# A change to a kernel

A Trainium2 kernel in raw Bass. Each change is traced through the code before it is run; then its result is given, and at the end why.

## The inputs

From the reference program:

~~~python
D_MODEL = 1024
BATCH = 1
SEQ = 1024
DEPTH = 2
DEC_BATCH = 8
DEC_SEQ = 8
PAST_LEN = 1024
PAGE_SIZE = 128
N_META = 16
N_MIXERS = 2
N_POOL_LAYERS = (DEPTH + 1) // 2
N_MLA_LAYERS = DEPTH // 2
POOL_WINDOWS = (2, 4, 8, 16)
N_POOL_GROUPS = len(POOL_WINDOWS)
POOL_GROUP = D_MODEL // N_POOL_GROUPS
POOL_STATE = max(POOL_WINDOWS) - 1
N_HEADS = 8
QK_NOPE = 128
QK_ROPE = 64
V_HEAD = 128
Q_LORA = D_MODEL // 2
KV_LORA = D_MODEL // 4
KV_ROW = KV_LORA + QK_ROPE
ROPE_THETA = 10000.0
SOFTMAX_SCALE = (QK_NOPE + QK_ROPE) ** -0.5
Q_BLOCK = 128
D_FF = -(-(8 * D_MODEL) // (3 * 256)) * 256
ALPHA = (2 * DEPTH) ** 0.25
BETA = (8 * DEPTH) ** -0.25
LN_EPS = 1e-5
RMS_EPS = 1e-6
NEG_INF = -1e30
kernel_name = "hybrid_pool_mla_deepnorm_step"
~~~

## The kernel

This version passes the check below. Parts that the changes do not touch are left out, as marked.

~~~python
from contextlib import ExitStack
import concourse.bass as bass
from concourse import mybir
F32 = mybir.dt.float32
F32R = mybir.dt.float32r
BF16 = mybir.dt.bfloat16
I32 = mybir.dt.int32
ALU = mybir.AluOpType
ACT = mybir.ActivationFunctionType
AX_X = mybir.AxisListType.X
AX_XY = mybir.AxisListType.XY
P = 128
D = 1024
DC = D // P
SEQ = 1024
META = 16
NSEQ = 8
NEW = 8
NS = NSEQ * NEW
PAST = 1024
PAGE = 128
NPAGE = PAST // PAGE
KEYS = SEQ + META
TOK = KEYS + NS
NT = 9
TAIL = META + NS
# ... lines 27 to 30 left out
H = 8
NOPE = 128
ROPE = 64
HALF = ROPE // 2
VH = 128
QL = 512
QC = QL // P
KVL = 256
KC = KVL // P
ROW = KVL + ROPE
# ... lines 41 to 45 left out
LN_EPS = 1e-5
RMS_EPS = 1e-6
# ... lines 48 to 67 stand in the diff
    return slice(t * P, t * P + rows(t))
def hybrid_trunk(nc, a):
    ctx = ExitStack()
    with ctx:
        BASE = 16512
        def place(name, shape, dt, offset):
            return nc.alloc_sbuf_tensor_at(name, shape, dt, offset=BASE + offset)
        def run_of(start, *specs):
            made, at = [], start
            for name, shape, dt in specs:
                made.append(place(name, shape, dt, at))
                n = 2 if dt == BF16 else 4
                for k in shape[1:]:
                    n *= k
                at += (n + 31) // 32 * 32
            assert at + BASE <= 229368, (specs[-1][0], at)
# ... lines 84 to 97 stand in the diff
        XH_AT = NT * D * 4
        XL_AT = XH_AT + DC * TOK * 4
# ... lines 100 to 103 left out
        (HH, HL, SG, HF), FFN_END = run_of(
            FFN_H,
            ("HH", [P, 2, TOK], F32R), ("HL", [P, 2, TOK], F32R),
            ("SG", [P, 2, TW], F32), ("HF", [P, 2, TW], F32))
        (PW, PLT, ST, BC, BP, BM, B8, BS, PSC, CST), _ = run_of(
            FFN_H,
            ("PW", [P, NG, 2, GC], F32), ("PLT", [P, 2, DC, P], F32), ("ST", [P, D], F32),
            ("BC", [P, NG, P], F32), ("BP", [P, NG, P], F32), ("BM", [P, NG, P], F32),
            ("B8", [P, NG, TAIL], F32), ("BS", [P, NG, TAIL], F32), ("PSC", [P, NG, GC], F32),
            ("CST", [P, P + NEW], F32))
        (WKH, WKL, WDH2, WDL2), _ = run_of(
            FFN_END, ("WKH", [P, DC, ROW], F32R), ("WKL", [P, DC, ROW], F32R),
            ("WDH2", [P, D], F32R), ("WDL2", [P, D], F32R))
        WKRAW = place("WKRAW", [P, DC, ROW], F32, FFN_END + DC * ROW * 4)
        (WQH, WQL, KVR, CQ, JUNK, GKV, GQ, SS, SR, KT1, KT2), LATENT_END = run_of(
            FREE,
            ("WQH", [P, DC, QL], F32R), ("WQL", [P, DC, QL], F32R),
            ("KVR", [P, 2, ROW + ROPE], F32), ("CQ", [P, 2, QL], F32), ("JUNK", [P, QL], F32),
            ("GKV", [P, KVL], F32), ("GQ", [P, QL], F32), ("SS", [P, 2, 2], F32), ("SR", [P, 2, 2], F32),
# ... lines 123 to 167 stand in the diff
            for x in sems:
                eng.sem_inc(x, 1)
        def slot(s):
            return s % 3
# ... lines 172 to 177 left out
        s_gb, s_bs, s_mv, s_sd, s_rs, s_xn, s_lp, s_lv, s_xr, s_tr, s_xh, s_xl = [sem(n) for n in (
# ... lines 179 to 191 left out
        m_kmm, m_qmm, m_cp, m_sq, m_sd, m_ri = (sem("m_kmm"), sem("m_qmm"), sem("m_cp"), sem("m_sq"),
                                                sem("m_sd"), sem("m_ri"))
        m_nrm, m_rt, m_ro, m_dup, m_tr, m_eva, m_evd = (sem("m_nrm"), sem("m_rt"), sem("m_ro"), sem("m_dup"),
                                                        sem("m_tr"), sem("m_eva"), sem("m_evd"))
        q_w, q_mm, q_cp, q_rt, q_ro, q_tr, q_ev, q_t8, q_e8 = [sem(n) for n in (
            "q_w", "q_mm", "q_cp", "q_rt", "q_ro", "q_tr", "q_ev", "q_t8", "q_e8")]
        h_w, h_wo = [sem("h_w0"), sem("h_w1")], [sem("h_wo0"), sem("h_wo1")]
        h_fill, h_fa, h_fd, h_qh, h_ql, h_kr, h_init, h_z = [sem(n) for n in (
            "h_fill", "h_fa", "h_fd", "h_qh", "h_ql", "h_kr", "h_init", "h_z")]
# ... lines 201 to 206 stand in the diff
            "c_pt", "c_w", "c_wo", "c_qs", "c_x", "c_xa", "c_xd", "c_s", "c_mx",
            "c_ex", "c_sm", "c_ri")]
        c_t, c_pv, c_oe, c_to, c_ot, c_ov, c_oo, c_wm, c_z, c_nh, c_nl, c_kn, c_ii = [sem(n) for n in (
# ... lines 210 to 214 left out
        ORDER = ((7, 8, 6, 0, 5, 1, 4, 2, 3), (0, 7, 8, 6, 3, 5, 1, 4, 2))
        NQ = len(ORDER[0])
        UNITS = [(h, q) for h in range(H) for q in ORDER[h % 2]]
        NU = len(UNITS)
# ... lines 219 to 255 left out
        for h_, q_ in UNITS:
# ... lines 257 to 261 left out
        def projection(h):
            return ([("q", h, k) for k in range(3)] + [("k", h, k) for k in range(3)] + [("t", h, 0)]
                    + [("v", h, k) for k in range(3)] + [("l", h, 0)])
        def output(h):
            return [("o", h, k) for k in range(2 * (NT - 1))]
        SIDE = projection(0)
# ... lines 268 to 293 stand in the diff
            return sum(1 for x in SIDE_DVE if x <= f)
        def wait_side(eng, f):
            if f in SIDE_DVE:
                eng.wait_ge(h_fd, dve_sides(f))
            else:
                eng.wait_ge(h_fa, act_sides(f))
# ... lines 300 to 303 left out
        def evacuate_side(eng, copy, f, low):
# ... lines 305 to 307 left out
            src = ps[:, b, :]
            eng.wait_ge(h_fill, f + 1)
            if kind in "qk":
# ... lines 311 to 313 left out
                if not low:
                    return copy(high[:, s, lo:hi], src[:, 0:hi - lo], scale)
                eng.wait_ge(h_fa, act_sides(f))
# ... lines 317 to 323 stand in the diff
                return copy(VT[0:META, NCH - 1, s, :], ps[0:META, b, 0:VH])
            if kind == "l":
# ... lines 326 to 337 left out
        def evacuate_pages(eng, copy, s, k):
            eng.wait_ge(c_x, 6 * s + k + 1)
            c, ks = k % 3, slice(512 * (k // 3), 512 * (k // 3) + 512)
            if c < 2:
                return copy(CT[:, c, ks], ps[:, k % 2, :])
            return copy(CPT[:, ks], ps[:, k % 2, :])
        def ln_vector(k):
            return LN_VECTOR[k]
# ... lines 346 to 357 left out
        def ln_deviation(act, k, t, r, m):
            act.wait_ge(s_mv, NT * k + t + 1)
            act.activation(SD[0:r, m:m + 1], MV[0:r, m, 1:2], ACT.Sqrt, bias=EPS[0:r, :]).then_inc(s_sd, 1)
        def ln_rows(act, k, t, r, m):
            act.wait_ge(s_rs, 2 * (NT * k + t + 1))
            row = XR[0:r, bass.ds(t, 1), :].rearrange("p o n -> p (o n)")
            act.activation(row, row, ACT.Identity, bias=NM[0:r, m:m + 1], scale=RS[0:r, m:m + 1]).then_inc(s_xn, 1)
        def ln_high(act, copy, k, t):
            r = rows(t)
            act.wait_ge(s_tr, NT * k + t + 1)
            b = ln_bank(k, t)
            copy(XH[:, :, cols(t)], ps[:, b:b + 2, :].rearrange("p a (c n) -> p (a c) n", n=P)[:, :, 0:r]
                 ).then_inc(s_xh, 1)
        def scaled_rows(act, copy, k, t):
            r = rows(t)
            act.wait_ge(s_tr, NT * k + t + 1)
            copy(XR[0:r, t, :], XR[0:r, t, :], ALPHA).then_inc(s_xr, 1)
# ... lines 375 to 381 stand in the diff
                scaled_rows(act, copy, k, t - LN_LAG[k])
# ... lines 383 to 386 left out
        def _(sp):
# ... lines 388 to 424 left out
            def ffn_loads(l):
# ... lines 426 to 429 left out
                for m in (0, 1):
# ... lines 431 to 437 stand in the diff
                sp.wait_ge(f_dlo[l], 1)
# ... lines 439 to 477 left out
            def head_weights(h):
                if h >= 2:
                    sp.wait_ge(h_fill, SIDE.index(("l", h - 2, 0)) + 1)
                s = h % 2
                sp.dma_start(WUQ[:, s], a["mla_w_uq"][0, :, h, 0:NOPE].rearrange("(c p) e -> p c e", p=P)
                             ).then_inc(h_w[s], 16)
                sp.dma_start(WUK[:, :, s, :], a["mla_w_uk"][0, :, h, :].rearrange("(c p) e -> p c e", p=P)
                             ).then_inc(h_w[s], 16)
# ... lines 486 to 497 stand in the diff
                head_weights(h)
# ... lines 499 to 536 stand in the diff
                if t < NT - 1:
                    sp.dma_start(a["o_y_prompt"][0, t * P:(t + 1) * P, :], XR[:, t, :]).then_inc(s_y, 16)
                else:
                    sp.dma_start(a["o_y_sample"].rearrange("s t d -> (s t) d"), XR[META:TAIL, t, :]).then_inc(s_y, 16)
# ... lines 541 to 545 left out
        def _(pe):
            start_at_one(pe, f_dmm[0], f_dmm[1], c_pv)
            def split_product(out, w, x, start, stop):
                pe.matmul(out, w[0], x[0], start=start, stop=False)
                pe.matmul(out, w[0], x[1], start=False, stop=False)
                return pe.matmul(out, w[1], x[0], start=False, stop=stop)
# ... lines 552 to 653 left out
            def swiglu(l):
# ... lines 655 to 669 left out
                if l == 0:
                    for t in range(NT - LN_LAG[1], 6):
# ... lines 672 to 682 stand in the diff
                        ln_transposes(2, 5)
                ins.then_inc(c_wm, 1)
# ... lines 685 to 769 left out
            def side(f):
# ... lines 771 to 795 left out
                elif kind == "l":
                    wait_side(pe, SIDE.index(("t", h, 0)))
# ... lines 798 to 812 stand in the diff
                s, n = h % 2, unit_q(q)[2]
                qc, r = unit_rows(q)
                mask_at = n - unit_q(q)[1]
                ks = slice(lo, hi)
# ... lines 817 to 890 left out
            def page_unit(s, k, b):
                c, half = k % 3, k // 3
                first = c * P if c < KC else ROW - P
# ... lines 894 to 900 stand in the diff
                if half == 0:
                    pe.wait_ge(c_xa, 1 + 3 * s + 2)
                    pe.wait_ge(c_xd, 1 + 3 * s + 1)
# ... lines 904 to 919 left out
            def probability_transposes(s):
# ... lines 921 to 925 left out
                pe.transpose(ps[:, 6, 3 * P:4 * P], PS[:, PAST:PAST + P], IDF[:]).then_inc(c_t, 1)
            def sample_outputs(s, b, between=None):
                pe.wait_ge(c_tt, 1 + 2 * s + 2)
                pe.wait_ge(c_oe, 1 + s)
                for k in range(NPAGE + 1):
# ... lines 931 to 937 stand in the diff
                        between(3 + k // 3)
                ins.then_inc(c_pv, 1)
# ... lines 940 to 949 left out
            def sample_step(s):
# ... lines 951 to 959 left out
                else:
                    sample_outputs(s - 1, slot(s - 1), lambda unit: page_unit(s + 1, unit, slot(s + 1)))
                page_unit(s + 1, 5, slot(s + 1))
# ... lines 963 to 991 stand in the diff
                ln_transposes(2, t)
            swiglu(1)
        @block.scalar
        def _(act):
# ... lines 996 to 1043 left out
            def swiglu(l):
                if l == 0:
# ... lines 1046 to 1053 left out
                    silu_and_split(l, 2, True)
                    split_down(l, 2)
# ... lines 1056 to 1063 stand in the diff
                    ln_deviation(act, 2, NT - 1, TAIL, NT - 1)
                    ln_rows(act, 2, NT - 1, TAIL, NT - 1)
# ... lines 1066 to 1080 left out
                copy(WDH2[:], RAWD[:]).then_inc(f_dhi[l], 1)
# ... lines 1082 to 1087 stand in the diff
                        latent_high(LATENT_HIGH.index(t))
            swiglu(0)
# ... lines 1090 to 1190 left out
            def sample_queries(s, b):
# ... lines 1192 to 1196 left out
                copy(QPQ[ROPE:P, b, :].rearrange("p (a n) -> p a n", a=2),
                     QPS[:, s].rearrange("p h t -> p (h t)").rearrange("p (a n) -> p a n", a=1
                     ).to_broadcast([ROPE, 2, NS])).then_inc(c_qs, 1)
            def latents_high(s, half, b):
                if half == 0:
                    act.wait_ge(c_pg[b], 16 * NPAGE * (s // 3 + 1))
# ... lines 1203 to 1209 stand in the diff
            def sample_probabilities(s, b):
                act.wait_ge(c_mx, 3 * s + 3)
                act.activation(PS[:, 0:PAST], bank2(2, P), ACT.Exp, bias=SMX[:, b, 2:3],
                               accum_out=SSM[:, b, 0:1]).then_inc(c_ex, 1)
# ... lines 1214 to 1238 left out
            def norm_rows(tiles):
                for t in tiles:
                    ln_deviation(act, 2, t, P, t)
                for t in tiles:
                    ln_rows(act, 2, t, P, t)
# ... lines 1244 to 1251 left out
            for s in (NSEQ - 2, NSEQ - 1):
# ... lines 1253 to 1257 left out
                sample_rows(s, slot(s))
# ... lines 1259 to 1265 stand in the diff
            start_at_one(dve, c_xd, c_tt, c_ot)
# ... lines 1267 to 1269 left out
            def ln_statistics(k, t, r, m):
# ... lines 1271 to 1280 left out
            def ln_scales(k, t, r, m):
                one = slice(m, m + 1)
                dve.wait_ge(s_sd, NT * k + t + 1)
                dve.reciprocal(RS[0:r, one], SD[0:r, one]).then_inc(s_rs, 1)
                dve.wait_ge(s_rs, 2 * (NT * k + t) + 1)
                dve.tensor_scalar(NM[0:r, one], MV[0:r, m, 0:1], RS[0:r, one], -1.0, ALU.mult, ALU.mult
                                  ).then_inc(s_rs, 1)
            def ln_gain(k, t):
                r = rows(t)
                first = sum(len(ln_vector(j)) for j in range(k)) + ln_vector(k).index(t)
                dve.wait_ge(s_gb, 32 * (k + 1))
                dve.wait_ge(s_xn, NT * k + t + 1)
# ... lines 1293 to 1298 stand in the diff
                b = ln_bank(k, t)
                dve.tensor_tensor(XL[:, :, cols(t)],
                                  ps[:, b:b + 2, :].rearrange("p a (c n) -> p (a c) n", n=P)[:, :, 0:r],
                                  XH[:, :, cols(t)].bitcast(F32), ALU.subtract).then_inc(s_xl, 1)
            def ln_step(k, t, row_ready, add):
                if t < NT:
# ... lines 1305 to 1314 stand in the diff
            dve.memset(EPR[:], RMS_EPS).then_inc(s_eps, 1)
# ... lines 1316 to 1371 left out
            def swiglu(l):
# ... lines 1373 to 1391 left out
                hidden_unit(l, NF - 1, False, 0)
# ... lines 1393 to 1398 stand in the diff
                    if l == 0 and t in LATENT_LOW:
# ... lines 1400 to 1443 left out
            def copy(out, in_, scale=1.0):
                if scale == 1.0:
                    return dve.tensor_copy(out, in_)
                return dve.tensor_scalar(out, in_, scale, None, ALU.mult)
# ... lines 1448 to 1450 left out
            def side_dve(f):
                if f in SIDE_DVE:
                    evacuate_side(dve, copy, f, True).then_inc(h_fd, 1)
# ... lines 1454 to 1463 left out
            def reciprocals(u):
                m, r = u % (2 * NQ), unit_q(UNITS[u][1])[1]
                dve.wait_ge(h_ex, ex_count(u))
                if extra(u):
                    dve.tensor_tensor(SM[:, m, 2:3], SM[:, m, 0:1], SM[:, m, 1:2], ALU.add).then_inc(h_sm, 1)
                    dve.wait_ge(h_sm, extras(u))
                    dve.reciprocal(RI[:, m:m + 1], SM[:, m, 2:3]).then_inc(h_ri, 1)
                else:
                    dve.reciprocal(RI[0:r, m:m + 1], SM[0:r, m, 0:1]).then_inc(h_ri, 1)
            def output_columns(u):
# ... lines 1474 to 1481 stand in the diff
            maxima(0)
# ... lines 1483 to 1500 left out
            def sample_maxima(s, b):
                dve.wait_ge(c_s, s + 1)
# ... lines 1503 to 1512 stand in the diff
                dve.wait_ge(c_tm, 1 + 2 * s + 1)
                dve.tensor_tensor(PST[:, 0:NPAGE, NS:2 * NS],
                                  ps[:, 4:6, :].rearrange("p a (k n) -> p (a k) n", n=P)[:, :, 0:NS],
                                  PST[:, 0:NPAGE, 0:NS].bitcast(F32), ALU.subtract).then_inc(c_tt, 1)
                dve.wait_ge(c_tm, 1 + 2 * s + 2)
                dve.tensor_tensor(PST[:, NPAGE, NS:2 * NS], ps[:, 6, 3 * P:3 * P + NS],
                                  PST[:, NPAGE, 0:NS].bitcast(F32), ALU.subtract).then_inc(c_tt, 1)
            def sample_columns(s):
                dve.wait_ge(c_to, s + 1)
                dve.tensor_copy(OLT[:, :, :, s, :].rearrange("p c h t -> p (c h) t"),
                                ps[:, 6, KVL:KVL + KC * NS].rearrange("p (c t) -> p c t", t=NEW)).then_inc(c_ot, 1)
            def sample_step(s):
                if s > 0:
                    probabilities_low(s - 1)
                evacuate_pages(dve, copy, s + 1, 1).then_inc(c_xd, 1)
                sample_maxima(s, slot(s))
# ... lines 1529 to 1535 stand in the diff
                    for t in ([0] if s == 0 else (1, 2, 3)):
# ... lines 1537 to 1563 stand in the diff
            dve.wait_ge(c_wm, 1)
            for half in (0, 1):
                ds = slice(512 * half, 512 * half + 512)
# ... lines 1567 to 1578 left out
        def _(pool):
# ... lines 1580 to 1634 left out
            def rope_queries(h, half):
                if h >= 2:
                    pool.wait_ge(h_s, NQ * (h - 1))
                at = ROPE * (h % 2)
# ... lines 1639 to 1641 left out
            def rope_queries_low(h):
                at = ROPE * (h % 2)
# ... lines 1644 to 1649 stand in the diff
            rope_queries_low(0)
            pool.wait_ge(h_ql, 1)
            pool.wait_ge(h_fill, 1)
            pool.memset(PR[:], 0.0).then_inc(h_init, 1)
            pool.memset(VT[:, NCH - 1], 0.0).then_inc(h_init, 1)
            pool.memset(ORW[:], 0.0).then_inc(h_init, 1)
            pool.wait_ge(h_init, 3)
            for u in range(NU):
                n = unit_q(UNITS[u][1])[2]
                if u >= 2:
# ... lines 1660 to 1665 stand in the diff
                    pool.wait_ge(h_qh, 2 * h + ROPE_AFTER.index(step) + 1)
                if h < H and step == ROPE_AFTER[2]:
                    pool.wait_ge(h_z, u + 1)
                    rope_queries_low(h)
                    pool.wait_ge(h_ql, h + 1)
            def latents_low(s, b):
                pool.wait_ge(c_x, 6 * (s + 1))
# ... lines 1673 to 1685 stand in the diff
            pool.memset(QPQ[:], 0.0).then_inc(c_z, 1)
# ... lines 1687 to 1750 left out
~~~

## The check

Each version is built for the chip and then run in the instruction-level simulator with its race detector on. The run must end, and the outputs must be finite and agree with the reference within bounds. A version can fail by a data race, a semaphore race, a deadlock, NaN or inf, wrong values, a read of memory that it has not written, or a refusal by the build. The simulator fills memory that was never written with NaN and refuses most reads of bytes that still belong to an earlier tile.

## Change 1, to the kernel above

~~~diff
--- before.py
+++ after.py
@@ -48,20 +48,24 @@
 NCH = NT
 LN_LAG = (3, 5, 0, 2)
 LOW_LAG = (3, 6, 0, 2)
-LN_VECTOR = ((3, 6), (2, 5, 8), (8,), (2, 5, 8))
+LN_VECTOR = ((3, 6), (), (8,), (6, 7, 8))
 LATENT_HIGH = (7, 10)
 LATENT_LOW = (8, 11)
 FIRST_TRANSPOSES = (({(1, 7): 6}, {(0, 5): 7, (1, 3): 8}, {}),
                     ({(0, 6): 3}, {(1, 7): 8}, {}))
 LAST_DOWN = ((), (0, 1), (2, 3, 4, 5, 6, 7, 8))
 BANKS = 4
-SHARE_FIRST = [(1, 1, 0)] * 4 + [(0, 1, 0)] * 3 + [(0, 0, 0)] * 2
-SHARE_ODD = [(0, 1, 1), (0, 2, 1), (1, 1, 1), (0, 1, 1), (0, 2, 2), (1, 2, 1), (1, 2, 1), (1, 1, 1), (0, 1, 1)]
-SHARE_EVEN = [(0, 2, 1)] + [(1, 1, 1)] * 8
-SHARE_LAST = [(0, 0, 0)] + [(0, 1, 1)] * 8
+FIRST_PLAN = [(1, 1, 0)] * 4 + [(0, 1, 0)] * 3 + [(0, 0, 0)] * 2
+ODD_PLAN = ("-", "a", "b"), ("-", "ab", "p"), ("p", "p", "p"), ("-", "a", "b"), ("-", "ab", "pp"), \
+           ("p", "ab", "p"), ("p", "ab", "pp"), ("-", "a", "b"), ("-", "a", "b")
+EVEN_PLAN = ("-", "ab", "p"), ("p", "p", "p"), ("p", "ab", "p"), ("p", "ab", "p"), ("p", "ab", "p"), \
+            ("p", "ab", "-"), ("-", "ab", "-"), ("-", "ab", "-"), ("-", "a", "b")
 ROPE_AFTER = (2, 4, 6)
 POOL_TILES = ((), (0,), (), (), (1,), (2,), (3,), (4, 5, 6, 7))
-PAGE_AFTER = (9, 11, 13, 15)
+PAGE_AFTER = (0, 1, 3, 5, 7, 8)
+WEIGHTS_WITH = ((), (0,), (1,), (2,), (5,), (6,), (), ())
+WEIGHTS_LAST = (3, 4)
+WEIGHTS_AFTER = (3, 5)
 def rows(t):
     return P if t < NT - 1 else TAIL
 def cols(t):
@@ -84,14 +88,14 @@
             return made, at
         def sem(name):
             return ctx.enter_context(nc.semaphore(name))
-        (XR, XH, XL, GB, RAWG, RAWD, OT8, IDF, IDB, MASK, MASK8, COS, SIN, BNS, MV, SD, RS, NM, EPS, EPR,
+        (XR, XH, XL, GB, RAWG, RAWD, COS, SIN, OT8, IDF, IDB, MASK, MASK8, BNS, MV, SD, RS, NM, EPS, EPR,
          PTAB), FREE = run_of(
             0,
             ("XR", [P, NT, D], F32), ("XH", [P, DC, TOK], F32R), ("XL", [P, DC, TOK], F32R),
             ("GB", [P, 2, D], F32),
-            ("RAWG", [P, 2, DC, P], F32), ("RAWD", [P, D], F32), ("OT8", [P, H, TAIL], F32),
+            ("RAWG", [P, 2, DC, P], F32), ("RAWD", [P, D], F32),
+            ("COS", [P, NT, HALF], F32), ("SIN", [P, NT, HALF], F32), ("OT8", [P, H, TAIL], F32),
             ("IDF", [P, P], F32), ("IDB", [P, P], BF16), ("MASK", [P, P], BF16), ("MASK8", [P, NEW], BF16),
-            ("COS", [P, NT, HALF], F32), ("SIN", [P, NT, HALF], F32),
             ("BNS", [P, 2, 6], F32), ("MV", [P, NT, 2], F32), ("SD", [P, NT], F32), ("RS", [P, NT], F32),
             ("NM", [P, NT], F32),
             ("EPS", [P, 1], F32), ("EPR", [P, 1], F32), ("PTAB", [1, NSEQ * NPAGE], I32))
@@ -123,45 +127,49 @@
             ("KT1", [P, 2, HALF], F32), ("KT2", [P, 2, HALF], F32))
         assert LATENT_END <= FFN_END
         MT = place("MT", [P, DC, TOK], F32, XH_AT)
-        WKT = place("WKT", [P, 2, KVL], F32, XH_AT + 7 * TOK * 4)
-        (QPT, QRS, OT), XL_END = run_of(
-            XL_AT, ("QPT", [P, QC, TOK], F32), ("QRS", [P, 2, TOK], F32R), ("OT", [P, 2, SEQ], F32))
+        WOL0 = place("WOL0", [P, D], F32R, XH_AT + 7 * TOK * 4)
+        WOR0 = place("WOR0", [P, D], F32, XH_AT + 7 * TOK * 4)
+        (QPT, QRS, OTH, OTL), XL_END = run_of(
+            XL_AT, ("QPT", [P, QC, TOK], F32), ("QRS", [P, 2, TOK], F32R), ("OTH", [P, SEQ], F32R),
+            ("OTL", [P, SEQ], F32R))
         assert XL_END <= XL_AT + DC * TOK * 4
-        (QTL, KTL), LOW_END = run_of(
-            XL_AT + DC * TOK * 4, ("QTL", [P, 2, TOK], F32R), ("KTL", [P, 2, KEYS], F32R))
-        assert LOW_END <= XL_AT + DC * TOK * 4 + (2 * D + 2 * DC * P + D) * 4
+        (QTL, KTL, WKT), LOW_AT = run_of(
+            XL_AT + DC * TOK * 4, ("QTL", [P, 2, TOK], F32R), ("KTL", [P, 2, KEYS], F32R), ("WKT", [P, KVL], F32))
+        WOL1, WOR1 = place("WOL1", [P, D], F32R, LOW_AT), place("WOR1", [P, D], F32, LOW_AT)
+        assert LOW_AT + D * 4 <= XL_AT + DC * TOK * 4 + (2 * D + 2 * DC * P + D + 2 * NT * HALF) * 4
         (QLT, QPS), FREE2 = run_of(
             FREE, ("QLT", [P, KC, NSEQ, H, NEW], F32),
             ("QPS", [ROPE, NSEQ, H, NEW], F32))
         (QR, QT1, QT2, QO), _ = run_of(
             FREE2, ("QR", [P, 2, H, 2, HALF], F32),
             ("QT1", [P, H, 2, HALF], F32), ("QT2", [P, H, 2, HALF], F32), ("QO", [P, 2, H, 2, HALF], F32))
-        (QTH, KTH, VT, PR, PTS, ORW, WUQ, WUK, WUV, WOP, KRH, KRL, MX, SM, RI), _ = run_of(
+        (QTH, KTH, VT, PR, PTS, ORW, WUQ, WUK, WUV, WOH, KRH, KRL, MX, SM, RI), _ = run_of(
             FREE2,
             ("QTH", [P, 2, TOK], F32R), ("KTH", [P, 2, KEYS], F32R), ("VT", [P, NCH, 2, VH], F32),
             ("PR", [P, 2, NCH * P], F32), ("PTS", [P, 2, NCH, P], F32), ("ORW", [P, 2, VH], F32),
             ("WUQ", [P, 2, QC, NOPE], F32), ("WUK", [P, KC, 2, NOPE], F32), ("WUV", [P, KC, 2, VH], F32),
-            ("WOP", [P, 2, D], F32), ("KRH", [P, KEYS], F32R), ("KRL", [P, KEYS], F32R),
+            ("WOH", [P, 2, D], F32R), ("KRH", [P, KEYS], F32R), ("KRL", [P, KEYS], F32R),
             ("MX", [P, 18, 3], F32), ("SM", [P, 18, 3], F32), ("RI", [P, 18], F32))
-        (CR, NR), SAMPLE_END = run_of(
-            XL_AT, ("CR", [P, 3, NPAGE, ROW], F32), ("NR", [P, 3, KVL], F32))
-        CRL = place("CRL", [P, 3, NPAGE, ROW], F32R, XL_AT)
-        NRL = place("NRL", [P, 3, KVL], F32R, XL_AT + 3 * NPAGE * ROW * 4)
-        assert SAMPLE_END <= XL_AT + DC * TOK * 4
+        PAGES_AT = (XL_AT, XL_AT + NPAGE * ROW * 4, FREE2)
+        CR = [place(f"CR{b}", [P, NPAGE, ROW], F32, at) for b, at in enumerate(PAGES_AT)]
+        CRL = [place(f"CRL{b}", [P, NPAGE, ROW], F32R, at) for b, at in enumerate(PAGES_AT)]
+        assert FREE2 + NPAGE * ROW * 4 <= FREE + 2 * 2 * DC * P * 4
         (CT, CPT, PST), ROOM = run_of(
             XH_AT, ("CT", [P, KC, PAST], F32), ("CPT", [P, PAST], F32), ("PST", [P, NPAGE + 1, 2 * NS], F32R))
         assert ROOM <= XH_AT + QC * TOK * 4
-        (WUVA, OLT), ROOM = run_of(
+        (WUVA, OLT), NEW_AT = run_of(
             XH_AT + QC * TOK * 4, ("WUVA", [P, KC, H, VH], F32), ("OLT", [P, KC, H, NSEQ, NEW], F32))
-        assert ROOM <= XH_AT + DC * TOK * 4
+        NR, NRL = place("NR", [P, 3, KVL], F32, NEW_AT), place("NRL", [P, 3, KVL], F32R, NEW_AT)
+        assert NEW_AT + 3 * KVL * 4 <= XH_AT + DC * TOK * 4
         (CH, PS, OS, NRH, QLS, QPQ, KNEW, SMX, SSM, SRI, IIF), ROOM = run_of(
             FREE + 2 * 2 * DC * P * 4,
             ("CH", [P, 2, NPAGE, KVL], F32R), ("PS", [P, (NPAGE + 1) * P], F32), ("OS", [P, KVL], F32),
             ("NRH", [P, 2, KVL], F32R),
             ("QLS", [P, 3, KC, 2 * NS], F32), ("QPQ", [P, 3, 2 * NS], F32), ("KNEW", [P, KC + 1, NS], F32),
             ("SMX", [P, 3, 3], F32), ("SSM", [P, 3, 3], F32), ("SRI", [P, 3], F32), ("IIF", [P, NS], F32))
-        assert FREE + 2 * 2 * DC * P * 4 >= FREE2 and ROOM <= FFN_END
+        assert ROOM <= FFN_END
         WOA = place("WOA", [P, H - 1, D], F32, FFN_END)
+        WOB = place("WOB", [P, D], F32, FREE + 2 * 2 * DC * P * 4)
         WQPE = RAWG[:].rearrange("p a b c -> p (a b c)").rearrange("p (c h e) -> p c h e", c=QC, h=H)
         ps = ctx.enter_context(nc.psum_tensor("ps", [P, 8, 512], F32))
         def start_at_one(eng, *sems):
@@ -201,6 +209,7 @@
         h_s, h_mx, h_ex, h_sm, h_ri, h_t, h_ta, h_td, h_pv, h_oe, h_to, h_te = [sem(n) for n in (
             "h_s", "h_mx", "h_ex", "h_sm", "h_ri", "h_t", "h_ta", "h_td", "h_pv", "h_oe", "h_to",
             "h_te")]
+        h_th, h_wh, h_wl = sem("h_th"), sem("h_wh"), sem("h_wl")
         c_pg, c_nr = [sem(f"c_pg{b}") for b in range(3)], [sem(f"c_nr{b}") for b in range(3)]
         c_tt, c_tm = sem("c_tt"), sem("c_tm")
         c_pt, c_w, c_wo, c_qs, c_x, c_xa, c_xd, c_s, c_mx, c_ex, c_sm, c_ri = [sem(n) for n in (
@@ -268,26 +277,37 @@
         BANK = [f % 4 for f in range(len(SIDE))]
         PLAN = []
         for h_ in range(H):
-            own = (projection(h_ + 1) if h_ + 1 < H else []) + (output(h_ - 1) if h_ > 0 else [])
-            share = (SHARE_FIRST if h_ == 0 else SHARE_LAST if h_ == H - 1 else SHARE_ODD if h_ % 2 else SHARE_EVEN)
-            assert sum(sum(x) for x in share) == len(own) and len(share) == NQ
-            for parts in share:
+            own = projection(h_ + 1) if h_ + 1 < H else []
+            for i_, q_ in enumerate(ORDER[h_ % 2]):
                 PLAN.append([])
                 u_ = len(PLAN) - 1
-                for x_, n_ in enumerate(parts):
-                    PLAN[-1].append(range(len(SIDE), len(SIDE) + n_))
-                    SIDE += own[:n_]
-                    own = own[n_:]
+                for x_ in range(3):
+                    made = []
+                    if h_ == 0:
+                        made = own[:FIRST_PLAN[i_][x_]]
+                        own = own[len(made):]
+                    else:
+                        for c_ in (ODD_PLAN if h_ % 2 else EVEN_PLAN)[i_][x_]:
+                            if c_ == "p" and own:
+                                made.append(own.pop(0))
+                            elif c_ in "ab":
+                                made.append(("o", h_ - 1, 2 * q_ + "ab".index(c_)))
+                    PLAN[-1].append(range(len(SIDE), len(SIDE) + len(made)))
+                    SIDE += made
                     later = range(u_, u_ + 2) if x_ == 0 else range(u_ + 1, u_ + 3)
                     held = any(extra(e) for e in later if e < NU)
-                    for f_ in range(n_):
+                    for f_ in made:
                         BANK.append(13 - EXTRA if held else 13 - BANK[-1] if BANK[-1] in (6, 7) else 6)
+            assert not own
         LAST_SIDE = range(len(SIDE), len(SIDE) + 2 * (NT - 1))
         SIDE += output(H - 1)
-        BANK += [4 + f % 4 for f in LAST_SIDE]
+        FIRST_LAST, TAIL_SIDE = LAST_SIDE[:10], LAST_SIDE[10:]
+        BANK += [4 + f % 4 for f in FIRST_LAST] + [f % 2 for f in TAIL_SIDE]
         NSIDE = len(SIDE)
         SIDE_ACT = [f for f, (kind, h, k) in enumerate(SIDE) if kind in "qktl" or (kind, k) == ("v", 1)]
         SIDE_DVE = [f for f, (kind, h, k) in enumerate(SIDE) if kind in "qko" or (kind, k % 2) == ("v", 0)]
+        def last_output(h):
+            return max(f for f, (kind, g, k) in enumerate(SIDE) if (kind, g) == ("o", h))
         def act_sides(f):
             return sum(1 for x in SIDE_ACT if x <= f)
         def dve_sides(f):
@@ -317,7 +337,7 @@
                 return eng.scalar_tensor_tensor(low_part[:, s, lo:hi], src[:, 0:hi - lo], scale,
                                                 high[:, s, lo:hi].bitcast(F32), ALU.mult, ALU.subtract)
             if kind == "t":
-                return copy(WKT[:, s, :], src[:, 0:KVL])
+                return copy(WKT[:], src[:, 0:KVL])
             if kind == "v":
                 if k < 2:
                     return copy(VT[:, 4 * k:4 * k + 4, s, :], src.rearrange("p (m v) -> p m v", v=VH))
@@ -375,7 +395,7 @@
         def ln_step_act(act, copy, k, t):
             if t < NT:
                 ln_deviation(act, k, t, rows(t), t)
-            if 1 <= t <= NT:
+            if 1 <= t <= NT and not (k % 2 == 1 and t == len(LAST_DOWN[1])) and not (k == 3 and t - 1 in ln_vector(k)):
                 ln_rows(act, k, t - 1, rows(t - 1), t - 1)
             if t >= LN_LAG[k] and k < 3:
                 ln_high(act, copy, k, t - LN_LAG[k])
@@ -431,7 +451,6 @@
                     sp.wait_ge(f_glo[l], m + 1)
                     load_gate_up(l, 1, m)
                 if l == 1:
-                    sp.wait_ge(c_wm, 1)
                     load_down(l, 0)
                 gain_bias_used(2 * l)
                 load_gain_bias(sp, 2 * l + 1)
@@ -486,12 +505,17 @@
                 sp.dma_start(WUV[:, :, s, :], a["mla_w_uv"][0, :, h, :].rearrange("(c p) e -> p c e", p=P)
                              ).then_inc(h_w[s], 16)
             def output_weights(h):
+                if h == 0:
+                    sp.wait_ge(m_qmm, NT)
+                if h == 1:
+                    sp.wait_ge(q_ro, 2 * NT)
                 if h >= 2:
-                    sp.wait_ge(h_fill, SIDE.index(("o", h - 2, 2 * NT - 3)) + 1)
-                sp.dma_start(WOP[:, h % 2, :], a["mla_w_o"][0, h * VH:(h + 1) * VH, :]).then_inc(h_wo[h % 2], 16)
-            for h in (0, 1):
-                head_weights(h)
-                output_weights(h)
+                    sp.wait_ge(h_fill, last_output(h - 2) + 1)
+                sp.dma_start((WOR0, WOR1)[h % 2][:], a["mla_w_o"][0, h * VH:(h + 1) * VH, :]).then_inc(h_wo[h % 2], 16)
+            head_weights(0)
+            head_weights(1)
+            output_weights(0)
+            output_weights(1)
             head_weights(2)
             head_weights(3)
             for h in range(4, H):
@@ -499,38 +523,46 @@
                 output_weights(h - 2)
             output_weights(H - 2)
             output_weights(H - 1)
-            sp.wait_ge(h_pv, NU)
             sp.wait_ge(c_pt, 16)
+            sp.wait_ge(h_ql, H)
             def load_pages(s, b):
                 pages = [sp.value_load(PTAB[0:1, bass.ds(s * NPAGE + k, 1)], min_val=0,
                                        max_val=a["cache_mla_l1"].shape[0] - 1) for k in range(NPAGE)]
                 if s >= 3:
                     sp.wait_ge(c_pv, s - 1)
                 for k, page in enumerate(pages):
-                    sp.dma_start(CR[:, b, k, :], a["cache_mla_l1"][bass.ds(page, 1)].rearrange("o r n -> (o r) n")
+                    sp.dma_start(CR[b][:, k, :], a["cache_mla_l1"][bass.ds(page, 1)].rearrange("o r n -> (o r) n")
                                  ).then_inc(c_pg[b], 16)
             def load_new(s, b):
                 sp.dma_start(NR[0:NEW, b, :], a["o_mla_sample"][s, :, 0:KVL]).then_inc(c_nr[b], 16)
-            for s in (0, 1):
-                load_pages(s, slot(s))
-            sp.wait_ge(h_fill, NSIDE)
+            def load_output(h, out):
+                sp.dma_start(out, a["mla_w_o"][0, h * VH:(h + 1) * VH, :]).then_inc(c_wo, 16)
+            load_pages(0, slot(0))
+            sp.wait_ge(h_s, NQ * (H - 1))
+            load_pages(1, slot(1))
+            sp.wait_ge(h_pv, NU)
+            load_pages(2, slot(2))
             load_gain_bias(sp, 2)
             sp.wait_ge(c_z, 4)
-            for s in (0, 1):
+            for s in range(NSEQ):
+                if s > 2:
+                    load_pages(s, slot(s))
                 load_new(s, slot(s))
-            for s in range(2, NSEQ):
-                load_pages(s, slot(s))
-                load_new(s, slot(s))
-                if s == 3:
+                if s == 0:
+                    sp.wait_ge(h_fill, LAST_SIDE.start + 1)
                     sp.wait_ge(c_kn, 1)
                     sp.dma_start(WUVA.rearrange("p c h v -> p c (h v)"),
                                  a["mla_w_uv"][0].rearrange("(c p) h v -> p c (h v)", p=P)).then_inc(c_w, 16)
-                    sp.dma_start(WOA[:], a["mla_w_o"][0, 0:(H - 1) * VH, :].rearrange("(h v) n -> v h n", v=VH)
-                                 ).then_inc(c_wo, 16)
-                    sp.dma_start(RAWD[:], a["mla_w_o"][0, (H - 1) * VH:H * VH, :]).then_inc(c_wo, 16)
+                for h in WEIGHTS_WITH[s]:
+                    load_output(h, WOA[:, h, :])
                 if s == 5:
                     load_gate_up(1, 0, 0)
                     load_gate_up(1, 0, 1)
+            sp.wait_ge(h_fill, NSIDE)
+            for h in WEIGHTS_LAST:
+                load_output(h, WOA[:, h, :])
+            sp.wait_ge(c_pv, 1 + NSEQ)
+            load_output(H - 1, WOB[:])
             ffn_loads(1)
             for t in range(NT):
                 wait_normed(sp, 3, t)
@@ -672,11 +704,11 @@
                         ln_transposes(1, t)
             def sample_product():
                 pe.wait_ge(c_ov, 1)
-                pe.wait_ge(c_wo, 32)
+                pe.wait_ge(c_wo, 16 * H)
                 for half in (0, 1):
                     ds = slice(half * 512, half * 512 + 512)
                     for h in range(H):
-                        w = WOA[:, h, ds] if h < H - 1 else RAWD[:, ds]
+                        w = WOA[:, h, ds] if h < H - 1 else WOB[:, ds]
                         ins = pe.matmul(ps[0:TAIL, 1 + 2 * half, :], OT8[:, h, :], w, start=(h == 0), stop=(h == H - 1))
                     if half == 0:
                         ln_transposes(2, 4)
@@ -798,15 +830,15 @@
                     wait_side(pe, SIDE.index(("q", h, 2)))
                     for c in range(KC):
                         for part in (QTH, QTL):
-                            ins = pe.matmul(ps[:, b, c * NS:(c + 1) * NS], WKT[:, s, c * P:(c + 1) * P],
+                            ins = pe.matmul(ps[:, b, c * NS:(c + 1) * NS], WKT[:, c * P:(c + 1) * P],
                                             part[:, s, KEYS:TOK].bitcast(F32), start=(part is QTH),
                                             stop=(part is QTL))
                 else:
-                    if k == 0:
-                        pe.wait_ge(h_te, NQ * (h + 1))
-                        pe.wait_ge(h_wo[s], 16 * (h // 2 + 1))
                     t, half = k // 2, slice(512 * (k % 2), 512 * (k % 2) + 512)
-                    ins = pe.matmul(ps[:, b, :], OT[:, s, cols(t)], WOP[:, s, half], start=True, stop=True)
+                    pe.wait_ge(h_te, UNITS.index((h, t)) + 1)
+                    pe.wait_ge(h_wl, h + 1)
+                    ins = split_product(ps[:, b, :], (OTH[:, cols(t)], OTL[:, cols(t)]),
+                                        (WOH[:, s, half], (WOL0, WOL1)[s][:, half]), True, True)
                 ins.then_inc(h_fill, 1)
             def score_piece(u, bank, lo, hi):
                 h, q = UNITS[u]
@@ -894,7 +926,7 @@
                 pe.wait_ge(c_xa if k % 2 == 0 else c_xd, 1 + 3 * s + k // 2)
                 for m in range(4):
                     ins = pe.transpose(ps[:, k % 2, m * P:(m + 1) * P],
-                                       CR[:, b, 4 * half + m, first:first + P], IDF[:])
+                                       CR[b][:, 4 * half + m, first:first + P], IDF[:])
                 ins.then_inc(c_x, 1)
             def sample_scores(s, half, b):
                 ks = slice(512 * half, 512 * half + 512)
@@ -931,7 +963,7 @@
                     if k in (0, NPAGE // 2, NPAGE):
                         pe.wait_ge(c_nl, 3 * s + 2 * k // NPAGE + 1)
                     high = CH[:, s % 2, k, :] if k < NPAGE else NRH[:, s % 2, :]
-                    low = CRL[:, b, k, 0:KVL] if k < NPAGE else NRL[:, b, :]
+                    low = CRL[b][:, k, 0:KVL] if k < NPAGE else NRL[:, b, :]
                     pe.matmul(ps[:, 6, 0:KVL], PST[:, k, :], high, start=(k == 0), stop=False)
                     ins = pe.matmul(ps[:, 6, 0:KVL], PST[:, k, :], low, start=False, stop=(k == NPAGE))
                     if between is not None and k in (1, 4):
@@ -963,29 +995,33 @@
                 sample_scores(s + 1, 0, slot(s + 1))
                 if s > 0:
                     sample_out_transposes(s - 1)
-            for n, f in enumerate(LAST_SIDE):
+            pe.wait_ge(c_pg[slot(0)], 16 * NPAGE)
+            for n, f in enumerate(FIRST_LAST):
                 side(f)
                 if n in PAGE_AFTER:
-                    if n == PAGE_AFTER[0]:
-                        pe.wait_ge(c_pg[slot(0)], 16 * NPAGE)
                     page_unit(0, PAGE_AFTER.index(n), slot(0))
-            for unit in range(len(PAGE_AFTER), 6):
-                page_unit(0, unit, slot(0))
-            pe.wait_ge(h_fa, len(SIDE_ACT))
-            pe.wait_ge(h_fd, len(SIDE_DVE))
+            for f in FIRST_LAST[-4:]:
+                wait_side(pe, f)
             sample_scores(0, 0, slot(0))
             for s in range(NSEQ - 1):
                 sample_step(s)
             sample_scores(NSEQ - 1, 1, slot(NSEQ - 1))
-            for s in (NSEQ - 2, NSEQ - 1):
+            for s, between, behind in ((NSEQ - 2, TAIL_SIDE[0:2], TAIL_SIDE[2:3]),
+                                       (NSEQ - 1, TAIL_SIDE[3:5], TAIL_SIDE[5:6])):
                 probability_transposes(s)
+                for f in between:
+                    side(f)
                 sample_outputs(s, slot(s))
+                for f in behind:
+                    side(f)
                 sample_out_transposes(s)
+            for f in TAIL_SIDE[-2:]:
+                wait_side(pe, f)
             pe.wait_ge(c_ot, 1 + NSEQ)
             pe.wait_ge(c_w, 16)
             for h in range(H):
                 for c in range(KC):
-                    ins = pe.matmul(ps[:, 0, h * NS:(h + 1) * NS], WUVA[:, c, h, :],
+                    ins = pe.matmul(ps[:, 3, h * NS:(h + 1) * NS], WUVA[:, c, h, :],
                                     OLT[:, c, h].rearrange("p s t -> p (s t)"), start=(c == 0), stop=(c == KC - 1))
             ins.then_inc(c_oo, 1)
             for t in (0, 1, 2):
@@ -1056,8 +1092,13 @@
                     act.wait_ge(m_wl, 16)
                     copy(WKH[:], WKRAW[:]).then_inc(m_whi, 1)
                 else:
-                    for t in range(4):
+                    for t in range(3):
                         ln_high(act, copy, 2, t)
+                    for t in (6, 7):
+                        ln_deviation(act, 2, t, P, t)
+                    for t in (6, 7):
+                        ln_rows(act, 2, t, P, t)
+                    ln_high(act, copy, 2, 3)
                     silu_unit(l, 0, True, 0)
                     for t in range(4, NT - 1):
                         ln_high(act, copy, 2, t)
@@ -1082,6 +1123,7 @@
                 silu_unit(l, NF - 1, False, 1)
                 for t in range(NT + LN_LAG[2 * l + 1]):
                     if t == len(LAST_DOWN[1]):
+                        ln_rows(act, 2 * l + 1, t - 1, P, t - 1)
                         silu_unit(l, NF - 1, False, 2)
                     ln_step_act(act, copy, 2 * l + 1, t)
                     if l == 0 and t in LATENT_HIGH:
@@ -1203,7 +1245,7 @@
                     if s >= 2:
                         act.wait_ge(c_pv, s)
                 ks = slice(4 * half, 4 * half + 4)
-                copy(CH[:, s % 2, ks, :], CR[:, b, ks, 0:KVL]).then_inc(c_nh, 1)
+                copy(CH[:, s % 2, ks, :], CR[b][:, ks, 0:KVL]).then_inc(c_nh, 1)
                 if half == 1:
                     act.wait_ge(c_nr[b], 16 * (s // 3 + 1))
                     copy(NRH[0:NEW, s % 2, :], NR[0:NEW, b, :]).then_inc(c_nh, 1)
@@ -1259,7 +1301,7 @@
                 if s == NSEQ - 2:
                     split_gate_up(1, 0, 0)
                     split_gate_up(1, 0, 1)
-            norm_rows(range(4, NSEQ))
+            norm_rows((4, 5))
             swiglu(1)
         @block.vector
         def _(dve):
@@ -1293,6 +1335,16 @@
                 dve.tensor_tensor(XR[0:r, t, :], XR[0:r, t, :], GB[0:r, 0, :], ALU.mult).then_inc(s_lv, 1)
                 dve.wait_ge(s_lv, 2 * first + 1)
                 dve.tensor_tensor(XR[0:r, t, :], XR[0:r, t, :], GB[0:r, 1, :], ALU.add).then_inc(s_lv, 1)
+            def ln_whole(k, t):
+                r = rows(t)
+                first = sum(len(ln_vector(j)) for j in range(k)) + ln_vector(k).index(t)
+                dve.wait_ge(s_gb, 32 * (k + 1))
+                dve.scalar_tensor_tensor(XR[0:r, t, :], XR[0:r, t, :], MV[0:r, t, 0:1], GB[0:r, 0, :], ALU.subtract,
+                                         ALU.mult).then_inc(s_lv, 1)
+                dve.wait_ge(s_lv, 2 * first + 1)
+                dve.wait_ge(s_rs, 2 * (NT * k + t + 1))
+                dve.scalar_tensor_tensor(XR[0:r, t, :], XR[0:r, t, :], RS[0:r, t:t + 1], GB[0:r, 1, :], ALU.mult,
+                                         ALU.add).then_inc(s_lv, 1)
             def ln_low(k, t):
                 r = rows(t)
                 dve.wait_ge(s_xh, NT * k + t + 1)
@@ -1305,10 +1357,13 @@
                     add(t)
                     row_ready(t)
                     ln_statistics(k, t, rows(t), t)
-                if 1 <= t <= NT:
+                if 1 <= t <= NT and not (k % 2 == 1 and t == len(LAST_DOWN[1])):
                     ln_scales(k, t - 1, rows(t - 1), t - 1)
-                if t >= 2 and t - 2 in ln_vector(k):
+                if k < 3 and t >= 2 and t - 2 in ln_vector(k):
                     ln_gain(k, t - 2)
+                if k == 3 and t == NT:
+                    for u in ln_vector(k):
+                        ln_whole(k, u)
                 if t >= LOW_LAG[k] and k < 3:
                     ln_low(k, t - LOW_LAG[k])
             dve.memset(EPS[:], LN_EPS).then_inc(s_eps, 1)
@@ -1393,6 +1448,7 @@
                 hidden_unit(l, NF - 1, False, 1)
                 for t in range(NT + LOW_LAG[2 * l + 1]):
                     if t == len(LAST_DOWN[1]):
+                        ln_scales(2 * l + 1, t - 1, P, t - 1)
                         hidden_unit(l, NF - 1, False, 2)
                     ln_step(2 * l + 1, t, lambda u: dve.wait_ge(s_row[2 * l + 1], BANKS + 2 * NT * (NF - 2) + 2 * u + 2),
                             lambda u: down_add(l, NF - 2, True, u))
@@ -1474,8 +1530,15 @@
                 h, q = UNITS[u]
                 qc, r, n = unit_q(q)
                 dve.wait_ge(h_to, u + 1)
-                out = OT8[:, h, 0:META] if q == NT - 1 else OT[:, h % 2, qc]
-                dve.tensor_copy(out, ps[:, 3, P:P + r]).then_inc(h_te, 1)
+                src = ps[:, 3, P:P + r]
+                if q == NT - 1:
+                    dve.tensor_copy(OT8[:, h, 0:META], src).then_inc(h_te, 1)
+                    return
+                if h > 0:
+                    dve.wait_ge(h_fill, SIDE.index(("o", h - 1, 2 * q + 1)) + 1)
+                dve.tensor_copy(OTH[:, qc], src).then_inc(h_th, 1)
+                dve.wait_ge(h_th, sum(1 for x in UNITS[:u + 1] if x[1] < NT - 1))
+                dve.tensor_tensor(OTL[:, qc], src, OTH[:, qc].bitcast(F32), ALU.subtract).then_inc(h_te, 1)
             dve.wait_ge(h_init, 3)
             for f in range(len(projection(0))):
                 side_dve(f)
@@ -1503,10 +1566,10 @@
                 dve.reduce_max(SMX[:, b, 0:1], bank2(2, P), AX_X, negate=True).then_inc(c_mx, 1)
                 dve.reduce_max(SMX[:, b, 1:2], ps[:, 7, 0:NEW], AX_X, negate=True).then_inc(c_mx, 1)
                 dve.wait_ge(c_mx, 3 * s + 2)
-                dve.tensor_tensor(SMX[:, b, 2:3], SMX[:, b, 0:1], SMX[:, b, 1:2], ALU.min).then_inc(c_mx, 1)
+                dve.tensor_scalar(SMX[:, b, 2:3], SMX[:, b, 0:1], SMX[:, b, 1:2], None, ALU.min).then_inc(c_mx, 1)
             def sample_sums(s, b):
                 dve.wait_ge(c_ex, 1 + 2 * s + 2)
-                dve.tensor_tensor(SSM[:, b, 2:3], SSM[:, b, 0:1], SSM[:, b, 1:2], ALU.add).then_inc(c_sm, 1)
+                dve.tensor_scalar(SSM[:, b, 2:3], SSM[:, b, 0:1], SSM[:, b, 1:2], None, ALU.add).then_inc(c_sm, 1)
                 dve.wait_ge(c_sm, s + 1)
                 dve.reciprocal(SRI[:, b:b + 1], SSM[:, b, 2:3]).then_inc(c_ri, 1)
             def probabilities_low(s):
@@ -1529,7 +1592,8 @@
                 evacuate_pages(dve, copy, s + 1, 3).then_inc(c_xd, 1)
                 sample_sums(s, slot(s))
                 evacuate_pages(dve, copy, s + 1, 5).then_inc(c_xd, 1)
-                ln_statistics(2, s, P, s)
+                if s < 5:
+                    ln_statistics(2, s, P, s)
                 if s > 0:
                     sample_columns(s - 1)
                 if s in (0, 3):
@@ -1537,27 +1601,34 @@
                         ln_scales(2, t, P, t)
             dve.wait_ge(c_kn, 1)
             dve.tensor_tensor(IIF[:], IDF[:, 0:NS], IDF[:, NS:2 * NS], ALU.add).then_inc(c_ii, 1)
-            for n, f in enumerate(LAST_SIDE):
+            for n, f in enumerate(FIRST_LAST):
                 side_dve(f)
                 if n in PAGE_AFTER and PAGE_AFTER.index(n) % 2 == 1:
                     evacuate_pages(dve, copy, 0, PAGE_AFTER.index(n)).then_inc(c_xd, 1)
-            for k in range(len(PAGE_AFTER) + 1, 6, 2):
-                evacuate_pages(dve, copy, 0, k).then_inc(c_xd, 1)
             for s in range(NSEQ - 1):
                 sample_step(s)
             sample_maxima(NSEQ - 1, slot(NSEQ - 1))
-            for s in (NSEQ - 2, NSEQ - 1):
-                probabilities_low(s)
-                if s == NSEQ - 2:
-                    sample_sums(NSEQ - 1, slot(NSEQ - 1))
-                    ln_statistics(2, NSEQ - 1, P, NSEQ - 1)
-                sample_columns(s)
+            probabilities_low(NSEQ - 2)
+            sample_sums(NSEQ - 1, slot(NSEQ - 1))
+            for f in TAIL_SIDE[0:3]:
+                side_dve(f)
+            sample_columns(NSEQ - 2)
+            probabilities_low(NSEQ - 1)
+            for f in TAIL_SIDE[3:6]:
+                side_dve(f)
+            ln_statistics(2, 5, P, 5)
+            sample_columns(NSEQ - 1)
+            for t in (4, 5):
+                ln_scales(2, t, P, t)
             dve.wait_ge(c_oo, 1)
-            dve.tensor_copy(OT8[:, :, META:TAIL], ps[:, 0, :].rearrange("p (h n) -> p h n", h=H)).then_inc(c_ov, 1)
-            for t in range(4, NSEQ):
+            dve.tensor_copy(OT8[:, :, META:TAIL], ps[:, 3, :].rearrange("p (h n) -> p h n", h=H)).then_inc(c_ov, 1)
+            for t in range(3):
+                ln_low(2, t)
+            for t in (6, 7):
+                ln_statistics(2, t, P, t)
+            for t in (6, 7):
                 ln_scales(2, t, P, t)
-            for t in range(4):
-                ln_low(2, t)
+            ln_low(2, 3)
             hidden_unit(1, 0, True, 0)
             ln_low(2, 4)
             ln_low(2, 5)
@@ -1644,6 +1715,13 @@
                 pool.wait_ge(h_qh, 2 * (h + 1))
                 pool.tensor_tensor(QRS[at:at + ROPE, h % 2, :], QPT[at:at + ROPE, h // 2, :],
                                    QRS[at:at + ROPE, h % 2, :].bitcast(F32), ALU.subtract).then_inc(h_ql, 1)
+            def output_weights_high(h):
+                pool.wait_ge(h_wo[h % 2], 16 * (h // 2 + 1))
+                pool.tensor_copy(WOH[:, h % 2, :], (WOR0, WOR1)[h % 2][:]).then_inc(h_wh, 1)
+            def output_weights_low(h):
+                pool.wait_ge(h_wh, h + 1)
+                pool.tensor_tensor((WOL0, WOL1)[h % 2][:], (WOR0, WOR1)[h % 2][:], WOH[:, h % 2, :].bitcast(F32),
+                                   ALU.subtract).then_inc(h_wl, 1)
             pool.wait_ge(q_ev, NT)
             rope_queries(0, 0)
             rope_queries(0, 1)
@@ -1660,6 +1738,10 @@
                     pool.wait_ge(h_t, GROUP_AT[u - 1])
                 pool.memset(PR[:, u % 2, n:(n + P - 1) // P * P], 0.0).then_inc(h_z, 1)
                 h, step = UNITS[u][0] + 1, u % NQ
+                if step == WEIGHTS_AFTER[0]:
+                    output_weights_high(h - 1)
+                if step == WEIGHTS_AFTER[1]:
+                    output_weights_low(h - 1)
                 if h < H and step in ROPE_AFTER[:2]:
                     pool.wait_ge(h_z, u + 1)
                     rope_queries(h, ROPE_AFTER.index(step))
@@ -1673,13 +1755,14 @@
                 for half in (0, 1):
                     ks = slice(4 * half, 4 * half + 4)
                     pool.wait_ge(c_nh, 3 * s + half + 1)
-                    pool.tensor_tensor(CRL[:, b, ks, 0:KVL], CR[:, b, ks, 0:KVL], CH[:, s % 2, ks, :].bitcast(F32),
+                    pool.tensor_tensor(CRL[b][:, ks, 0:KVL], CR[b][:, ks, 0:KVL], CH[:, s % 2, ks, :].bitcast(F32),
                                        ALU.subtract).then_inc(c_nl, 1)
                 pool.wait_ge(c_nh, 3 * s + 3)
                 pool.tensor_tensor(NRL[0:NEW, b, :], NR[0:NEW, b, :], NRH[0:NEW, s % 2, :].bitcast(F32),
                                    ALU.subtract).then_inc(c_nl, 1)
-            pool.wait_ge(h_fill, NSIDE)
             pool.wait_ge(h_pv, NU)
+            pool.wait_ge(h_fill, LAST_SIDE.start)
+            pool.wait_ge(c_kn, 1)
             pool.memset(NRL[:].bitcast(F32), 0.0).then_inc(c_z, 1)
             pool.memset(NRH[:].bitcast(F32), 0.0).then_inc(c_z, 1)
             pool.memset(PS[:, PAST:PAST + P], 0.0).then_inc(c_z, 1)
~~~

### Trace

1. Inventory, in diff order.
   - Constants: `LN_VECTOR`, side plans, `PAGE_AFTER`, weight schedules.
   - Layout: COS/SIN follow RAWD. WKT shrinks and moves. New WOL0/WOR0, WOL1/WOR1, OTH/OTL and WOH. CR splits into three places; NR moves; WOB is new.
   - `h_th`, `h_wh`, `h_wl`. PLAN/BANK/LAST_SIDE are split.
   - ACT skips or moves some `ln_rows`.
   - SP drops the `c_wm` wait and reorders loads.
   - PE: split output product, tail sides on banks 0/1, value product on bank 3.
   - DVE: `ln_whole`, OTH/OTL, `tensor_scalar` forms, new tail.
   - Pool: weight split, and an earlier start of the sample memsets.

2. Plan counts. A projection is 3+3+1+3+1 = 11. `FIRST_PLAN` gives 8+3 = 11. The odd plan has p's 1,3,2,2,3 = 11; the even plan has 1,3,2,2,2,1 = 11, so `assert not own` holds. Letters a/b skip position 2 (odd, q=8) and position 1 (even, q=8). SIDE reaches 88+112 = 200; LAST_SIDE is 200..215, FIRST_LAST 200..209 on banks 4..7, TAIL 210..215 on banks 0,1,0,1,0,1.

3. Are the OTH columns reused too early? `output_columns` waits for `("o", h - 1, 2 * q + 1)` filled before it overwrites q. That side sits in the same unit's plan. The side waits `h_te` for (h-1,q). Odd head position 4 has q=3, whose producer is position 8 of the previous head, five units back. `h_th` counts units with q<8, as its increments do; `h_te` follows OTL. The reuse is ordered.

4. Output weights. SP loads WOR (h≥2) after `last_output(h - 2)`. Pool waits `h_wo`, writes WOH, waits `h_wh`, then writes WOL over WOR in place. PE waits `h_wl` h+1. For head 2, SP's waits are met during head 1 and Pool needs the weights at step 3 of head 2; head 7 needs the last output of 5, met in head 6. No cycle appears. Copy and subtract are SBUF-only, so legal on Pool.

5. Bytes. From XL's end: QTL 8832, KTL 8320, WKT 1024 make LOW_AT 17152+1024 = 18176, and +4096 = 22272 ≤ 22784. WOL1 covers COS and part of SIN; SP waits `q_ro` 2*NT, the rope's results. Its increments are left out. WOR0 lies in row 7 of XH (30912..35008) and is loaded after `m_qmm` NT; 4096 ≤ 4416.

6. Pages. CR0 is XL 0..10240 over QPT (0..17664), loaded after `h_ql` 8, Pool's last read of QPT. CR1 is 10240..20480 over QPT and QRS[0] (17664..22080), loaded after `h_s` 63, when even head 6 is scored; head 7 uses QRS[1]. CR2 is FREE+6144..16384 over QTH/KTH, after `h_pv` NU; the assert holds exactly. OTH/OTL at 26496..34688 are clear of pages while the tail sides read them. Split gate weights later cover CR2; the visible ACT order puts them in the s=6 tail, past the output of 5.

7. NR sits at XH 29952..33024, over WOL0. Could Pool's memset strike a live WOL0? Pool waits `h_fill` 200, so head 6's products are done, and head 7 reads WOL1. MT row 6 is released by `c_kn`. Does `c_kn` depend on `c_z`? In the passing order `c_z` needed all sides filled while DVE evacuated the last sides only after `c_kn`; it therefore could not depend on `c_z`. No deadlock.

8. WOA against WOH. FREE is 134592. The assert on the run after FFN_END puts FFN_END at most FREE+49592. WOH[:,1] is FREE+64256..68352. Left-out widths decide FFN_END exactly; HH+HL 17664, G 16384, D high/low 8192 and SG+HF 5888 (if TW is 368) give 48128. Then WOA[3] and WOA[4] are the slices over WOH[:,1], and both wait `h_fill` NSIDE. WOA[2] touches only WOH[:,0], already done; 5 and 6 fall on KRH/KRL, dead after `h_pv` NU.

9. Product weights: SP issues 0,1,2,5,6, then 3,4, then WOB, 8×16 = 128, matching `pe.wait_ge(c_wo, 16 * H)`. WOB overlays CH and waits `c_pv` 9, all outputs done.

10. The removed `c_wm` wait: RAWD no longer holds head 7's weights for the sample product, so the load itself does not need that wait. Does the later `split_down(1, 0)` overwrite WOB, if D high lies there? Its place is left out. ACT's visible order has `ln_high` 4..7, and tiles 6 and 7 are transposed after `ins.then_inc(c_wm, 1)` as the printed pieces suggest, so a split behind them is ordered. This stays an open spot.

11. Tail schedule. PE: transposes(6), 210, 211, outputs(6), 212 (needs 210 evacuated), out transposes(6), transposes(7), 213, 214, outputs(7), 215. DVE: low(6), sums(7), 210..212, columns(6), low(7), 213..215, statistics 5, columns(7). Side 212 needs sums(7), hence ACT's exp(7); even if ACT places rows(6) first, `c_pv` is already raised. DVE's 212 follows PE's 212, and columns(6) follows. It runs through.

12. Same-engine reads. The Trainium skill's Vector page warns that DRAIN does not make read-after-write safe. XR[5] (210, 211): DVE's 213 waits a PE fill that waited 211. XR[6], XR[7]: PE waits `TAIL_SIDE[-2:]` before `c_oo`, and DVE waits `c_oo` before statistics 6 and 7. XR[0..4] are covered by the waits on the last four of FIRST_LAST before the scores.

13. Pages in FIRST_LAST: DVE evacuates 1, 3, 5 after n=1, 5, 8, and PE unit 3 waits `c_xd` 2, from page 1. Banks 0/1 hold scores already exponentiated. Bank 3's value product follows exp(7); `c_ov` precedes the half-1 product on bank 3. Whether `ln_bank(2, 0..2)` avoids bank 3 is left out.

14. Norms. For k=1 and 3, tile 1's scales and rows move ahead of part 2 on both engines, once each. `ln_whole` runs for 6, 7, 8 at t=9: first = 3, waits 7, 9, 11 match two increments each. It computes ((x-mean)·g)·rs+b, as needed. ACT skips the same tiles, the last of all, so earlier `s_xn` counts stand. For k=2, DVE low 0..2, statistics 6,7, scales, low 3 mirrors ACT's high 0..2, deviations, rows, high 3.

15. `tensor_scalar(SMX.., SMX[1:2], None, ALU.min)` takes an fp32 [P,1] scalar, which the Vector page allows.

16. Weighing: no printed fault is found. The riskiest new access is WOB, read until `c_wm` with that SP wait gone; ACT's wait on tiles 6 and 7 appears to close it. Next is WOR0 over XH row 7, closed by `sp.wait_ge(m_qmm, NT)`. The forecast is a pass, with doubt on the left-out split and bank lines.

Verdict before the run: it passes the check (chance of passing: 77 in 100).

### Result

The version passed the check. It also gave the right result on a Trainium2 chip.

## Why change 1 passed

A near version read memory that it had not written, or went out of bounds:

~~~text
RuntimeError: Attempt to read data for sbuf tensor WOH_131 (id: 88) accessed memory that's potentially conflicting with
  - WOA_161 (line 78, 
~~~

From that version to this one:

~~~diff
--- before.py
+++ after.py
@@ -64,6 +64,6 @@
 POOL_TILES = ((), (0,), (), (), (1,), (2,), (3,), (4, 5, 6, 7))
 PAGE_AFTER = (0, 1, 3, 5, 7, 8)
-WEIGHTS_WITH = ((), (0,), (1,), (2,), (3,), (6,), (), ())
-WEIGHTS_LAST = (4, 5)
+WEIGHTS_WITH = ((), (0,), (1,), (2,), (5,), (6,), (), ())
+WEIGHTS_LAST = (3, 4)
 WEIGHTS_AFTER = (3, 5)
 def rows(t):
~~~

The tightest place is the head-7 output tail. `WOA`, placed at `FFN_END`, overlies `WOH`, whose slot 1 spans FREE+64256 to 68352. With FFN_END at FREE+48128, a value resting on the left-out `TW` and weight layout, `WOA[:, 3]` spans 60416 to 64512 and `WOA[:, 4]` 64512 to 68608; both overlap it. `WOA[:, 5]` starts 256 bytes past its end.

Sides 210 to 215 now run beside the last two samples and still read `WOH[:, 1, half]` through `split_product`. The lines that keep this right are `sp.wait_ge(h_fill, NSIDE)` followed by the loads of `WEIGHTS_LAST = (3, 4)`: 216 fills mean that every output product has been counted.

The near version had `(3,)` at s = 4 and `(4, 5)` last. Slice 3 could land before the tail products, and the simulator refused a read of `WOH_131` against `WOA_161`. The message names the tensors but not the instructions or slice; the slice follows from the lines that differ. The deciding rule comes from the message and the stated check: most reads under the old name are refused while the bytes belong to another tensor. Before the change `sp.wait_ge(h_pv, NU)` and `sp.wait_ge(h_fill, NSIDE)` both preceded the `WOA` load, so the old `WOP` reads were over.

The trace in hindsight. Step 8 decided it: it placed slices 3 and 4 over `WOH[:, 1]` and tied both to `h_fill` NSIDE. The near run bears this out for slice 3 alone, since slice 4 already waited there; slice 4 rests on the byte count. Step 8 took `TW` as 368 and the weight sizes from left-out lines. Step 7 inferred the independence of `c_kn` from the passing order. Steps 5, 10 and 13 rested on left-out `q_ro`, split and `ln_bank` lines. Step 16 named `WOB` and `WOR0` as the riskiest accesses and did not name `WOA` over `WOH`, where the near run failed. The pass and the right result on the chip show no fault at the open `WOB` and bank spots, but do not display the unseen lines that order them.

To carry over. When products are moved later to run beside the next phase, add up the byte range of each slice loaded early over their operands, and check that every overlapping slice waits for the last moved product.
